# A change to a kernel

A Trainium2 kernel in raw Bass. Each change is traced through the code before it is run; then its result is given, and at the end why.

## The inputs

From the reference program:

~~~python
D_MODEL = 1024
BATCH = 1
SEQ = 128
DEPTH = 4
DEC_BATCH = 1
DEC_SEQ = 256
PAST_LEN = 128
GRID_W = 64
N_MIXERS = 4
N_LAYERS_POOL = (DEPTH + 3) // 4
N_LAYERS_SSD = (DEPTH + 2) // 4
N_LAYERS_CONV = (DEPTH + 1) // 4
N_LAYERS_ATTN = DEPTH // 4
N_MOD = 6
EPS = 1e-6
POOL_WINDOWS = (2, 4, 8, 16)
POOL_GROUP = D_MODEL // len(POOL_WINDOWS)
SSD_D_INNER = 2 * D_MODEL
SSD_HEAD_DIM = 64
SSD_HEADS = SSD_D_INNER // SSD_HEAD_DIM
SSD_GROUPS = 8
SSD_STATE = 128
SSD_CONV = 3
SSD_CHUNK = 128
SSD_GN = SSD_GROUPS * SSD_STATE
SSD_CONV_DIM = SSD_D_INNER + 2 * SSD_GN
SSD_IN_DIM = SSD_D_INNER + SSD_CONV_DIM + 2 * SSD_HEADS
CONF_KERNEL = 31
ATTN_HEADS = 8
ATTN_KV_HEADS = 2
ATTN_HEAD_DIM = 128
ROPE_THETA = 10000.0
Q_BLOCK = 128
FFN_DIM = 2816
FFN_CONV = 3
kernel_name = 'hybrid_diffusion_prefix_trunk_step'
~~~

The reference program's inputs, by name, type and shape:

~~~text
x_prompt: float32 [1, 128, 1024]
x_sample: float32 [1, 256, 1024]
state_ssd: float32 [1, 1, 2, 32, 64, 128]
cache_k: float32 [1, 1, 128, 2, 128]
cache_v: float32 [1, 1, 128, 2, 128]
c: float32 [1, 1024]
c_ctx: float32 [1024]
w_mod: float32 [4, 1024, 6144]
b_mod: float32 [4, 6144]
norm_g: float32 [4, 4, 1024]
pool_w: float32 [1, 4, 256, 256]
pool_scale: float32 [1, 1024]
ssd_w_in: float32 [1, 1024, 6208]
ssd_conv_w: float32 [1, 3, 4096]
ssd_conv_b: float32 [1, 4096]
ssd_dt_bias: float32 [1, 2, 32]
ssd_a_log: float32 [1, 2, 32]
ssd_d: float32 [1, 2, 32]
ssd_norm_g: float32 [1, 2048]
ssd_w_out: float32 [1, 2048, 1024]
conf_w_in: float32 [1, 1024, 2048]
conf_b_in: float32 [1, 2048]
conf_dw: float32 [1, 31, 1024]
conf_dw_b: float32 [1, 1024]
conf_ln_g: float32 [1, 1024]
conf_ln_b: float32 [1, 1024]
conf_w_out: float32 [1, 1024, 1024]
conf_b_out: float32 [1, 1024]
attn_w_qkv: float32 [1, 1024, 1536]
attn_q_g: float32 [1, 128]
attn_k_g: float32 [1, 128]
attn_w_o: float32 [1, 1024, 1024]
ffn_w_in: float32 [4, 1024, 5632]
ffn_dw: float32 [4, 3, 5632]
ffn_dw_b: float32 [4, 5632]
ffn_w_out: float32 [4, 2816, 1024]
~~~

## The kernel

This version passes the check below. Parts that the changes do not touch are left out, as marked.

~~~python
from contextlib import ExitStack
import numpy as np
import concourse.bass as bass
from concourse import mybir
F32 = mybir.dt.float32
F32R = mybir.dt.float32r
BF16 = mybir.dt.bfloat16
ALU = mybir.AluOpType
ACT = mybir.ActivationFunctionType
AX = mybir.AxisListType
P = 128
D = 1024
KD = D // P
# ... lines 14 to 27 left out
INNER = 2048
SSD_HEADS, HEAD = 32, 64
GROUPS, STATE = 8, 128
HPG = SSD_HEADS // GROUPS
GW = HPG * HEAD
KI = INNER // P
CONV_TILES = KI + 2 * GROUPS
# ... lines 35 to 41 stand in the diff
CGAP_AT = [REACH, 2 * REACH + 1 + CTX]
CONVOLVED = CGAP - TAPS31 + 1
CONV_DVE = 3
CONV_PE = KD - CONV_DVE
# ... lines 46 to 57 left out
C_DWB, C_LNG, C_LNB, C_ALL = (C_BIN + k * KD for k in (2, 3, 4, 5))
AH, AKV, AD = 8, 2, 128
REP = AH // AKV
PAST = 128
# ... lines 62 to 66 left out
A_COS, A_SIN, A_PERM, A_G, A_V, A_ALL = 0, LAT, 2 * LAT, 2 * LAT + AD, 2 * LAT + AD + 2, 2 * LAT + AD + 2 + AKV * AD
SLOTS = 4
# ... lines 69 to 99 left out
        s.n0, s.conv0 = n, conv
# ... lines 101 to 114 left out
    slot, uses, before, last, count = [], [], [], {}, {}
# ... lines 116 to 124 left out
def build_trunk(nc, a, out):
    lin, order, owner, dve_at = plan()
    phases, mod_slot, mod_uses, mod_before = mod_plan()
    chunks = len(owner)
    with ExitStack() as ctx:
        def sb(name, shape, dt=F32, stack=ctx):
            return stack.enter_context(nc.sbuf_tensor(name, shape, dt))
        def sem(name):
            return ctx.enter_context(nc.semaphore(name))
# ... lines 134 to 137 left out
        stage = sb("stage", [P, 2, KD, P])
        raw = sb("raw", [P, SLOTS, WIDE])
        w_hi = sb("w_hi", [P, SLOTS, WIDE], F32R)
        w_lo = sb("w_lo", [P, SLOTS, WIDE], F32R)
# ... lines 142 to 147 stand in the diff
        tri = sb("tri", [P, 2, P])
        modc = sb("modc", [P, 2, 6, 2, KD])
        coef = sb("coef", [P, 2, 4, 2, KD])
        gains = sb("gains", [P, DEPTH, 4, KD])
# ... lines 152 to 184 left out
        with ExitStack() as part:
            mod_y = []
            for i, count in enumerate((2, 3, 2)):
                with ExitStack() as under:
                    m = sb(f"mod_y{i}", [P, count, 2 * D], F32, under)
                mod_y += [(m, k) for k in range(count)]
                sb(f"mod_y_under{i}", [P, KI, COLS], F32, part)
        with ExitStack() as part:
            zt = sb("zt", [P, KI, COLS], F32, part)
# ... lines 194 to 202 stand in the diff
            y_lo = sb("y_lo", [P, KI, COLS], F32R, part)
        with ExitStack() as part:
            conf_tab = sb("conf_tab", [P, C_ALL], F32, part)
            linear_half = sb("linear_half", [P, HALF_SLOTS, COLS], F32, part)
# ... lines 207 to 230 left out
        g_hi, g_lo = g[:, :, 0, :], g[:, :, 1, :]
        flat_mod = mod_raw[:, :, :].rearrange("p s n -> p (s n)")
        flat_gb = gb[:, :, :].rearrange("p s n -> p (s n)")
        flat_wk = wk[:, :, :].rearrange("p s n -> p (s n)")
# ... lines 235 to 250 stand in the diff
        ln_sq = flat_wk[:, 0:4 * CONVOLVED].rearrange("p (s n) -> p s n", s=4)
        ln_std = flat_stage[:, 0:CONVOLVED]
        ln_inv = flat_stage[:, 512:512 + CONVOLVED]
        pair = [ctx.enter_context(nc.psum_tensor(f"pair{i}", [P, 1024], F32)) for i in range(4)]
        def bank(i):
            return pair[i // 2][:, i % 2 * 512:(i % 2 + 1) * 512]
# ... lines 257 to 270 left out
        w_loaded = [sem(f"w_loaded{i}") for i in range(SLOTS)]
# ... lines 272 to 314 left out
        z_dt = sem("z_dt")
        dt_pe = sem("dt_pe")
        dt_act = sem("dt_act")
        xbc_ready = sem("xbc_ready")
        s_turned = sem("s_turned")
        s_copied = sem("s_copied")
# ... lines 321 to 330 stand in the diff
        s_taken = sem("s_taken")
        s_y = sem("s_y")
        s_out = sem("s_out")
        state_loaded = [sem(f"state_loaded{i}") for i in range(2)]
# ... lines 335 to 408 left out
        def steps():
            for g in range(GROUPS):
                for c in range(3):
                    yield g, c, 3 * g + c, 2 * g + c - 1
# ... lines 413 to 418 stand in the diff
            return [(0, 1), (0,), (1,)][c]
        def units():
            for h in range(AH):
                for c in range(3):
# ... lines 423 to 442 left out
        class Chain:
            def __init__(self, engine, semaphore):
                self.engine, self.sem, self.n = engine, semaphore, 0
            def did(self, ins):
                ins.then_inc(self.sem, 1)
                self.n += 1
                return self.n
            def wait(self, n=None):
                self.engine.wait_ge(self.sem, self.n if n is None else n)
        @block.sync
        def _(sp):
# ... lines 454 to 460 left out
            def load_to(n):
                while done[0] < n:
                    m = done[0]
                    s = owner[m]
                    if m >= SLOTS:
                        sp.wait_ge(w_low_pool, m - SLOTS + 1)
                        sp.wait_ge(w_low_dve, dve_at[m - SLOTS])
                    sp.dma_start(raw[:, m % SLOTS, 0:s.width], a[s.name][m - s.n0]).then_inc(w_loaded[m % SLOTS], 16)
                    done[0] += 1
            def load_gate(t):
# ... lines 471 to 473 left out
                sp.dma_start(gb[:, :, :].rearrange("p s n -> p (s n)"),
                             rows_dram[2 + t:3 + t, :].broadcast_to([P, 2 * D])).then_inc(gb_loaded, 16)
# ... lines 476 to 482 left out
            sp.dma_start(rowc[:, :], a["pool_scale"].broadcast_to([P, D])).then_inc(loaded0, 16)
# ... lines 484 to 489 left out
            for r in range(2):
                sp.wait_ge(row_stored[r], 16)
                sp.dma_start(row0[:, r, :, :].rearrange("p s n -> p (s n)"),
                             rows_dram[r:r + 1, :].broadcast_to([P, 2 * D])).then_inc(row0_loaded, 16)
# ... lines 494 to 611 left out
        def _(pool):
            done = [0]
            def low_to(n):
                while done[0] < min(n, chunks):
                    m = done[0]
                    w = low_split(owner[m])
                    pool.wait_ge(w_rounded, m + 1)
                    pool.tensor_tensor(w_lo[:, m % SLOTS, 0:w], raw[:, m % SLOTS, 0:w],
                                       w_hi[:, m % SLOTS, 0:w].bitcast(F32), ALU.subtract).then_inc(w_low_pool, 1)
                    done[0] += 1
            def unit_low(t, c):
                e, cols = event(t, c), slice(AT[c], AT[c] + P)
                pool.wait_ge(h_hi_ready, e + 1)
                pool.tensor_tensor(h_lo[:, 0:4, cols], stage[:, e % 2, 0:4, :], h_hi[:, 0:4, cols].bitcast(F32),
                                   ALU.subtract).then_inc(h_lo_pool, 1)
# ... lines 627 to 633 left out
            pool.memset(ident[:, :], 0.0).then_inc(consts, 1)
# ... lines 635 to 638 left out
            pool.memset(tri[:, :, :], 1.0).then_inc(tri_init, 1)
            pool.memset(ones[:, :], 1.0).then_inc(consts, 1)
            pool.wait_ge(consts, 4)
            pool.wait_ge(tri_init, 1)
            for d in range(2):
                sign = -1 if d else 1
                pool.affine_select(out=tri[:, d, :], in_=tri[:, d, :], compare_op=ALU.is_ge, fill=0.0, base=0,
                                   pattern=[[sign, P]], channel_multiplier=-sign).then_inc(consts, 1)
# ... lines 647 to 653 stand in the diff
                        h0 = d * SSD_HEADS + g * HPG
                        ins = pool.tensor_tensor(x_end[:, d, :].rearrange("p (h q) -> p h q", h=HPG), xt,
# ... lines 656 to 668 stand in the diff
                            cs = c_scaled[v % 2][:, d, :].rearrange("p (h i) -> p h i", h=HPG)
                            c0 = AT[c]
                            pool.tensor_tensor(cs, cs, xbc[:, KI + GROUPS + g, c0:c0 + P].unsqueeze(1).broadcast_to(
                                [P, HPG, P]), ALU.mult).then_inc(s_cs, 1)
# ... lines 673 to 679 stand in the diff
                        pool.tensor_tensor(ssd_sum, ssd_sq[:, 0, :], ssd_sq[:, 1, :], ALU.add).then_inc(y_sq_added, 1)
# ... lines 681 to 686 stand in the diff
                pool.wait_ge(mod_used, end_pieces(3)[-1] + 1)
                end = 0
                for k, (_, w, _) in enumerate(STREAMS):
                    pool.memset(glu[:, :, end:CGAP_AT[k]], 0.0)
# ... lines 691 to 699 left out
            def rope_pool():
                n0 = lin["qk"].n0
                pool.wait_ge(attn_loaded, 32)
                for i, t in enumerate(QK_ORDER):
                    low_to(n0 + i + 5)
                    pool.wait_ge(qk_normed, i + 1)
                    to = q_turned[:, t, :] if t < AH else k_all[:, t - AH, PAST:]
                    pool.tensor_tensor(to, qkv[:, t, LAT0:LAT0 + LAT], attn_tab[:, A_COS:A_COS + LAT],
                                       ALU.mult).then_inc(qk_cos, 1)
            low_to(lin["pool"].n0 + 2)
            transition(0, lin["ffn_in0"].n0)
# ... lines 711 to 717 stand in the diff
                if l == 2:
                    conf_pool()
                    low_to(lin["conf_out"].n0 + KD)
                    transition(4, lin["ffn_in2"].n0)
                if l == 3:
                    rope_pool()
                    low_to(lin["attn_out"].n0 + KD)
# ... lines 725 to 729 left out
        def _(act):
            done = [0]
            def round_to(n):
                while done[0] < min(n, chunks):
                    m = done[0]
                    w = owner[m].width
                    act.wait_ge(w_loaded[m % SLOTS], 16 * (m // SLOTS + 1))
                    if m >= SLOTS:
                        act.wait_ge(w_used, m - SLOTS + 1)
                    act.activation(w_hi[:, m % SLOTS, 0:w], raw[:, m % SLOTS, 0:w], ACT.Copy).then_inc(w_rounded, 1)
                    done[0] += 1
            def root(i):
                act.wait_ge(ssq_ready, i + 1)
                act.activation(std[:, i:i + 1], ssq[:, i:i + 1], ACT.Sqrt, scale=1.0 / D,
                               bias=eps_col[:, 0:1]).then_inc(std_ready, 1)
# ... lines 745 to 765 left out
            def unit_stage(t, c):
# ... lines 767 to 774 left out
                for k in range(4):
                    ins = act.activation(stage[:, e % 2, k, :], pair[3][:, k * P:(k + 1) * P], ACT.Identity,
                                         scale=coef[:, l % 2, part, s, k:k + 1],
                                         bias=modc[:, l % 2, SHIFT1 if part else SHIFT0, s, k:k + 1])
                ins.then_inc(stage_act, 1)
            def unit_high(t, c):
# ... lines 781 to 783 left out
                act.activation(h_hi[:, :, cols], stage[:, e % 2, :, :], ACT.Copy).then_inc(h_hi_ready, 1)
# ... lines 785 to 800 left out
            def copy_row(r):
# ... lines 802 to 804 left out
                act.activation(grow[:, r % 2, :], ROW_BANK[0:16, 0:P], ACT.Copy).then_inc(row_copied, 1)
# ... lines 806 to 808 left out
            def ffn_in(l):
                s = lin[f"ffn_in{l}"]
                p0 = l * PAIRS
                for j in range(FFN_TILES):
                    c, pr = s.conv0 + j, j // 2
                    if j % 2 == 0 and j:
                        act.wait_ge(gate_ready, p0 + pr)
                        act.activation(g_hi[:, pr - 1, :], gate[:, (pr - 1) % 2, :], ACT.Copy).then_inc(g_hi_ready, 1)
                    act.wait_ge(w_used, s.n0 + j + 1)
                    act.activation(acc[:, j % 4, :], tile_bank(j)[:, 0:COLS], ACT.Identity, scale=taps[:, l, j, 1:2],
                                   bias=taps[:, l, j, 3:4]).then_inc(acc_ready, 1)
# ... lines 820 to 826 left out
                act.activation(g_hi[:, PAIRS - 1, :], gate[:, (PAIRS - 1) % 2, :], ACT.Copy).then_inc(g_hi_ready, 1)
            def ssd_conv():
                s = lin["ssd_conv"]
                for j in range(CONV_TILES):
                    act.wait_ge(w_used, s.n0 + j + 1)
                    act.activation(xbc[:, j, :], tile_bank(j)[:, 0:COLS], ACT.Identity, scale=ssd_taps[:, j, 1:2],
                                   bias=ssd_taps[:, j, 3:4]).then_inc(acc_ready, 1)
# ... lines 834 to 846 left out
            def dt_prepare():
                act.activation(rowc[:, 960:1024], dt_rows[:, 1, :], ACT.Exp).then_inc(dt_act, 1)
                act.wait_ge(w_used, lin["ssd_dt"].n0 + 1)
                act.activation(dt_columns, bank(7)[0:NDT, 0:COLS], ACT.Copy).then_inc(evac, 1)
                round_to(lin["ssd_dt"].n0 + 5)
                z_evac(0)
                act.wait_ge(z_dt, 3)
# ... lines 854 to 891 stand in the diff
                    act.wait_ge(yz_ready, m + 1)
                    if m >= 4:
                        act.wait_ge(y_sq_added, m - 4 if m > 4 else 1)
# ... lines 895 to 901 stand in the diff
            def conf_mix():
                s = lin["conf_in"]
                act.wait_ge(conf_loaded, 16)
                def conv_evac(k):
                    m = CONV_DVE + k
                    act.wait_ge(pe_tap, k + 1)
                    act.activation(convolved[:, m, :], bank(4 + k % 2)[:, 0:CONVOLVED], ACT.Identity,
                                   bias=conf_tab[:, C_DWB + m:C_DWB + m + 1]).then_inc(pe_conv, 1)
# ... lines 910 to 938 left out
                act.activation(ln_std, bank(7)[:, 0:CONVOLVED], ACT.Sqrt, scale=1.0 / D,
                               bias=eps_col[:, 0:1]).then_inc(ln_std_ready, 1)
                for m in range(KD + 1):
                    if m < KD:
                        act.wait_ge(ln_scaled, m + 1)
                        act.activation(convolved[:, m, :], convolved[:, m, :], ACT.Silu,
                                       scale=conf_tab[:, C_LNG + m:C_LNG + m + 1],
                                       bias=conf_tab[:, C_LNB + m:C_LNB + m + 1]).then_inc(mid_ready, 1)
# ... lines 947 to 952 left out
            def qk_mix():
                s = lin["qk"]
                for i in range(QK + 1):
# ... lines 956 to 965 left out
                    if i:
# ... lines 967 to 969 left out
                        act.activation(qk_std[:, (i - 1) % 2, :], bank(6 + (i - 1) % 2)[:, 0:COLS], ACT.Sqrt, scale=1.0 / AD,
                                       bias=eps_col[:, 0:1]).then_inc(qk_std_ready, 1)
# ... lines 972 to 979 left out
            def attn_act():
                for u in range(3 * AH + 3):
                    if u < 3 * AH:
# ... lines 983 to 987 left out
                        act.activation(prob[:, u % 2, 0:w], bank(u % 2)[:, 0:w], ACT.Exp, scale=SCALE,
                                       bias=neg_max[:, u % 2:u % 2 + 1], accum_out=row_sum[:, u % 2:u % 2 + 1]
# ... lines 990 to 1051 left out
        def _(vec):
            ch = Chain(vec, dve)
            done = [0]
            units_made = [0]
            def low_to(n):
                while done[0] < min(n, chunks):
                    m = done[0]
                    s = owner[m]
                    w0, w1 = low_split(s), s.width
                    if w0 < w1:
                        vec.wait_ge(w_rounded, m + 1)
                        vec.tensor_tensor(w_lo[:, m % SLOTS, w0:w1], raw[:, m % SLOTS, w0:w1],
                                          w_hi[:, m % SLOTS, w0:w1].bitcast(F32), ALU.subtract).then_inc(w_low_dve, 1)
                    done[0] += 1
# ... lines 1066 to 1100 left out
            def weigh(t, c):
                e, s = event(t, c), STREAM[c]
                to = wk[:, e % 2, :]
# ... lines 1104 to 1168 left out
            def ffn_in(l):
                s = lin[f"ffn_in{l}"]
                p0 = l * PAIRS
                for j in range(FFN_TILES):
# ... lines 1173 to 1175 left out
                    vec.scalar_tensor_tensor(out=acc[:, j % 4, 1:COLS], in0=b[:, 0:COLS - 1], scalar=taps[:, l, j, 0:1],
                                             in1=acc[:, j % 4, 1:COLS], op0=ALU.mult, op1=ALU.add).then_inc(tap_first, 1)
                    if j % 2 == 0 and j:
                        vec.wait_ge(g_hi_ready, p0 + pr)
                        vec.tensor_tensor(g_lo[:, pr - 1, :], gate[:, (pr - 1) % 2, :], g_hi[:, pr - 1, :].bitcast(F32),
                                          ALU.subtract).then_inc(g_lo_ready, 1)
                    vec.wait_ge(tap_first, c + 1)
                    vec.scalar_tensor_tensor(out=acc[:, j % 4, 0:COLS - 1], in0=b[:, 1:COLS], scalar=taps[:, l, j, 2:3],
                                             in1=acc[:, j % 4, 0:COLS - 1], op0=ALU.mult, op1=ALU.add).then_inc(conv_done, 1)
# ... lines 1185 to 1191 left out
                vec.tensor_tensor(g_lo[:, PAIRS - 1, :], gate[:, (PAIRS - 1) % 2, :], g_hi[:, PAIRS - 1, :].bitcast(F32),
                                  ALU.subtract).then_inc(g_lo_ready, 1)
            def ssd_conv():
                s = lin["ssd_conv"]
                for j in range(CONV_TILES):
# ... lines 1197 to 1199 left out
                    vec.scalar_tensor_tensor(out=xbc[:, j, 1:COLS], in0=b[:, 0:COLS - 1], scalar=ssd_taps[:, j, 0:1],
                                             in1=xbc[:, j, 1:COLS], op0=ALU.mult, op1=ALU.add).then_inc(tap_first, 1)
                    vec.wait_ge(tap_first, c + 1)
                    vec.scalar_tensor_tensor(out=xbc[:, j, 0:COLS - 1], in0=b[:, 1:COLS], scalar=ssd_taps[:, j, 2:3],
                                             in1=xbc[:, j, 0:COLS - 1], op0=ALU.mult, op1=ALU.add).then_inc(conv_done, 1)
                    low_to(s.n0 + j + 5)
                low_to(lin["ssd_z"].n0 + 4)
            def dt_prepare():
                n = [0]
                def link(ins):
                    n[0] += 1
                    ins.then_inc(z_dt, 1)
                    vec.wait_ge(z_dt, n[0])
                r, v, mag, e, q = (rowc[:, j * 192:(j + 1) * 192] for j in range(5))
                v3 = v.rearrange("p (c h) -> p c h", c=3)
                vec.wait_ge(dt_pe, 1)
# ... lines 1216 to 1219 left out
                vec.wait_ge(dt_act, 2)
                link(vec.tensor_scalar(r, e, 2.0, None, ALU.add))
                link(vec.reciprocal(r, r))
                link(vec.tensor_tensor(r, r, e, ALU.mult))
                link(vec.tensor_tensor(mag, r, r, ALU.mult))
                link(vec.tensor_scalar(q, mag, 1.0 / 15, None, ALU.mult))
                for k in (13, 11, 9, 7, 5, 3):
                    link(vec.scalar_tensor_tensor(out=q, in0=q, scalar=1.0 / k, in1=mag, op0=ALU.add, op1=ALU.mult))
                link(vec.scalar_tensor_tensor(out=q, in0=q, scalar=1.0, in1=r, op0=ALU.add, op1=ALU.mult))
# ... lines 1229 to 1249 stand in the diff
                ch.did(vec.tensor_tensor(skip, skip, ssd_cols[:, 1, :], ALU.add))
                ch.wait()
                def output(g, c, u):
                    vec.wait_ge(s_y, u + 1)
                    c0 = AT[c]
                    for t in range(2):
                        k = 2 * g + t
                        ins = vec.scalar_tensor_tensor(
                            out=xbc[:, k, c0:c0 + P], in0=xbc[:, k, c0:c0 + P], scalar=skip[:, k:k + 1],
                            in1=bank(4 + u % 2)[:, t * P:(t + 1) * P], op0=ALU.mult, op1=ALU.add)
                        if t:
                            ins.then_inc(s_out, 1)
                        else:
                            ch.did(ins)
                def take_state(g, c, u):
                    vec.wait_ge(s_state, u + 1)
                    if c == 0:
                        if g:
                            vec.wait_ge(state_stored, 16 * g)
                        vec.tensor_copy(state_new, bank(6).rearrange("p (d n) -> p d n", d=2)).then_inc(s_taken, 1)
                        return
                    d = c - 1
                    h0 = d * SSD_HEADS + g * HPG
                    if c == 1:
                        vec.wait_ge(state_loaded[g % 2], 16 * (g // 2 + 1))
                    if g:
                        vec.wait_ge(s_y, 3 * g)
                    n = ch.did(vec.tensor_tensor(
                        state1[:, d, :].rearrange("p (h q) -> p h q", h=HPG),
                        state0[:, g % 2, d, :].rearrange("p (h q) -> p h q", h=HPG),
                        full_decay[:, c, h0:h0 + HPG].unsqueeze(2).broadcast_to([P, HPG, HEAD]), ALU.mult))
                    ch.wait(n)
# ... lines 1282 to 1314 stand in the diff
                for step in ALL_STEPS[-SCAN_LAG:]:
                    output(*step[:3])
            def ssd_end():
                n0 = lin["ssd_out"].n0
                vec.wait_ge(s_out, 3 * GROUPS)
                vec.wait_ge(s_y, 3 * GROUPS)
                def y_low(m):
                    vec.wait_ge(y_hi_ready, m + 1)
                    vec.scalar_tensor_tensor(out=y_lo[:, m, :], in0=xbc[:, m, :], scalar=ssd_cols[:, 2, m:m + 1],
                                             in1=y_hi[:, m, :].bitcast(F32), op0=ALU.mult, op1=ALU.subtract
                                             ).then_inc(y_lo_ready, 1)
                for m in range(KI):
# ... lines 1327 to 1334 stand in the diff
                vec.wait_ge(conf_loaded, 16)
                ch.did(vec.tensor_tensor(ident4[:, :], ident[:, 0:LANES], ident[:, LANES:2 * LANES], ALU.add))
                for q in range(2, QUARTER):
                    ch.wait()
                    ch.did(vec.tensor_tensor(ident4[:, :], ident4[:, :], ident[:, q * LANES:(q + 1) * LANES], ALU.add))
                ch.wait()
# ... lines 1341 to 1348 left out
                for group in CONV_GROUPS:
                    size = len(group)
                    base = group[0] * TAPS31
                    for m in group:
                        vec.wait_ge(glu_ready, 1 + 2 * m + 2)
                        vec.tensor_scalar(convolved[:, m, :], glu[:, m, 0:CONVOLVED], conf_tab[:, m * TAPS31:m * TAPS31 + 1],
                                          conf_tab[:, C_DWB + m:C_DWB + m + 1], ALU.mult, ALU.add).then_inc(conf_tap, 1)
                    for k in range(1, TAPS31):
                        for m in group:
                            vec.wait_ge(conf_tap, base + size * (k - 1) + m - group[0] + 1)
                            vec.scalar_tensor_tensor(
                                out=convolved[:, m, :], in0=glu[:, m, k:k + CONVOLVED],
                                scalar=conf_tab[:, m * TAPS31 + k:m * TAPS31 + k + 1],
                                in1=convolved[:, m, :], op0=ALU.mult, op1=ALU.add).then_inc(conf_tap, 1)
                vec.wait_ge(ln_sum, 1)
                for m in range(KD):
                    vec.scalar_tensor_tensor(out=convolved[:, m, :], in0=bank(6)[:, 0:CONVOLVED], scalar=-1.0 / D,
                                             in1=convolved[:, m, :], op0=ALU.mult, op1=ALU.add).then_inc(ln_centred, 1)
# ... lines 1367 to 1383 left out
            def qk_mix():
                n0 = lin["qk"].n0
                vec.wait_ge(attn_loaded, 32)
                def rotate(i):
# ... lines 1388 to 1393 left out
                    to = q_turned[:, t, :] if t < AH else k_all[:, t - AH, PAST:]
                    vec.wait_ge(qk_cos, i + 1)
                    vec.wait_ge(qk_sin, i + 1)
                    vec.tensor_tensor(to, to, rot_sin[:, i % 2, :], ALU.add).then_inc(qk_turned, 1)
# ... lines 1398 to 1497 left out
        def _(ten):
# ... lines 1499 to 1501 left out
            def mod_piece(p):
# ... lines 1503 to 1507 left out
                to = mod_bank(i)
                for k in range(2):
                    for q in range(4):
                        ins = ten.matmul(to[32 * q:32 * q + 32, :], cond32[:, 2 * j + k, :], w[:, k, :, q, :],
                                         start=j == 0 and k == 0, stop=j == MOD_PIECES - 1 and k == 1,
                                         skip_group_check=True)
# ... lines 1514 to 1558 left out
            def out_part(hi, lo, k, n, c, first, last):
                cols = slice(AT[c], AT[c] + P)
                for half in range(2):
                    to = bank(2 * c + half)
# ... lines 1563 to 1611 left out
            def z_tiles(first, last):
                z = lin["ssd_z"]
                for m in range(first, last):
# ... lines 1615 to 1619 left out
                    tile(z_bank(m)[:, 0:COLS], z.n0 + m, P, slice(0, COLS)).then_inc(w_used, 1)
            def dt_prepare():
                dt = lin["ssd_dt"]
                chunk_ready(dt.n0)
                tile(bank(7)[0:NDT, 0:COLS], dt.n0, NDT, slice(0, COLS)).then_inc(w_used, 1)
                z_tiles(0, 1)
                ten.wait_ge(evac, EVAC_DT + 1)
                for c in range(3):
                    ins = ten.transpose(bank(6)[:, c * NDT:(c + 1) * NDT], dt_columns[:, AT[c]:AT[c] + P],
# ... lines 1629 to 1676 stand in the diff
                        ten.wait_ge(s_copied, u - 1)
                    b = bank(u % 2)
                    cols = slice(c0, c0 + P)
                    ten.transpose(b[:, 0:P], xbc[:, KI + g, cols], ident[:, :])
                    for t in range(2):
                        ten.transpose(b[:, (t + 1) * P:(t + 2) * P], xbc[:, 2 * g + t, cols], ident[:, :])
                    ten.matmul(b[:, 3 * P:], xbc[:, KI + g, cols], xbc[:, KI + GROUPS + g, cols],
                               start=True, stop=True).then_inc(s_turned, 1)
# ... lines 1685 to 1703 stand in the diff
                for j in range(CONV_TILES):
                    if j >= 4:
                        ten.wait_ge(conv_done, conv.conv0 + j - 3)
                    in_tile(conv, j, 1)
# ... lines 1708 to 1710 left out
                def ready(k):
                    ten.wait_ge(y_lo_ready, k + 1)
                    if k == KI - TAIL:
                        ten.wait_ge(y_sq_added, KI - 1)
                        for c in range(3):
                            ins = ten.matmul(bank(6)[:, c:c + 1], ssd_sum[:, AT[c]:AT[c] + P], ones[:, 0:1], start=True,
                                             stop=True, skip_group_check=True)
                        ins.then_inc(y_sum, 1)
# ... lines 1719 to 1725 stand in the diff
                in_start(3)
                def conv(k):
                    if k >= 2:
                        ten.wait_ge(pe_conv, k - 1)
# ... lines 1730 to 1769 left out
            def attn():
# ... lines 1771 to 1831 left out
                def values(h, c, u):
# ... lines 1833 to 1836 left out
                    if c:
                        rows = [attn_tab[:, A_V + kv.start:A_V + kv.stop], v_rows[:, 1, kv], v_rows[:, 2, kv]]
                    else:
                        rows = [v_rows[:, 0, kv]]
# ... lines 1841 to 1859 left out
            def pool_mix():
# ... lines 1861 to 1870 left out
                for k in range(KD):
# ... lines 1872 to 1874 left out
                    ten.matmul(bank(6 + k % 2)[:, 0:LAT0], h_rows[:, 0, ks], pool_m[:, g, 0:LAT0], start=True, stop=True,
                               skip_group_check=True)
# ... lines 1877 to 1886 left out
                for c in range(3):
# ... lines 1888 to 1892 left out
                    for g in range(4):
                        to = pair[c][:, g * 256:(g + 1) * 256]
# ... lines 1895 to 1943 left out
def lay_out(i):
# ... lines 1945 to 1968 left out
    halves = [t for p in range(KD) for t in (p, KD + p)]
# ... lines 1970 to 2016 left out
~~~

## The check

Each version is built for the chip and then run in the instruction-level simulator with its race detector on. The run must end, and the outputs must be finite and agree with the reference within bounds. A version can fail by a data race, a semaphore race, a deadlock, NaN or inf, wrong values, a read of memory that it has not written, or a refusal by the build. The simulator fills memory that was never written with NaN and refuses most reads of bytes that still belong to an earlier tile.

## Change 1, to the kernel above

~~~diff
--- before.py
+++ after.py
@@ -35,7 +35,10 @@
 NDT = 2 * SSD_HEADS
 SCAN_LAG = 2
 SCAN_SLOTS = SCAN_LAG + 1
-DT_DVE = 20
+DT_ADT = 18
+DT_DVE = DT_ADT + 2
+FAR = 2.0 ** 100
+DT_LEAST = 1e-37
 TAPS31 = 31
 REACH = TAPS31 // 2
 CGAP = REACH + CTX + REACH + 1 + LAT + REACH
@@ -142,6 +145,9 @@
         mod_raw = sb("mod_raw", [P, 2, 2 * D])
         gb = sb("gb", [P, 2, D])
         rowc = sb("rowc", [P, D])
+        with ExitStack() as part:
+            cum_rows = sb("cum_rows", [P, 3, P], F32R, part)
+            head_row = sb("head_row", [P, NDT], F32R, part)
         junk = sb("junk", [P, D], BF16)
         ident = sb("ident", [P, P])
         ones = sb("ones", [P, P])
@@ -194,9 +200,9 @@
             xbc = sb("xbc", [P, CONV_TILES, COLS], F32, part)
             state0 = sb("state0", [P, 2, 2, GW], F32, part)
             dtv = sb("dtv", [P, 3, NDT], F32, part)
-            adt = sb("adt", [P, 3, NDT], F32, part)
-            neg_cum = sb("neg_cum", [P, 3, NDT], F32, part)
-            back_cum = sb("back_cum", [P, 3, SSD_HEADS], F32, part)
+            shift = sb("shift", [P, 3, NDT], F32, part)
+            ident_r = sb("ident_r", [P, P], F32R, part)
+            outside = sb("outside", [P, 2, P], F32R, part)
         with ExitStack() as part:
             y_hi = sb("y_hi", [P, KI, COLS], F32R, part)
             sb("y_between", [P, KI, COLS], F32, part)
@@ -235,16 +241,17 @@
         flat_stage = stage[:, :, :, :].rearrange("p s k n -> p (s k n)")
         def by_dir(ap):
             return ap.rearrange("p (d n) -> p d n", d=2)
-        decay = [by_dir(flat_mod[:, k * 1024:(k + 1) * 1024]) for k in range(SCAN_SLOTS)]
+        decay = [flat_mod[:, k * 512:(k + 1) * 512] for k in range(SCAN_SLOTS)]
+        decay_back = [flat_mod[:, 1536 + k * 512:2048 + k * 512] for k in range(2)]
         c_scaled = [by_dir(flat_mod[:, 3072:4096]), by_dir(flat_gb[:, 1024:2048])]
-        turned = flat_gb[:, 0:1024].rearrange("p (u n) -> p u n", u=2)
-        x_dt = [by_dir(flat_wk[:, k * 512:(k + 1) * 512]) for k in range(SCAN_SLOTS)]
+        turned = [flat_gb[:, 0:512], flat_gb[:, 512:1024], flat_wk[:, 0:512]]
+        adt = flat_wk[:, 512:704].rearrange("p (c h) -> p c h", c=3)
+        log_dt = flat_wk[:, 704:896]
         x_end = by_dir(flat_wk[:, 1536:2048])
         state_new = by_dir(flat_stage[:, 0:512])
         to_end = flat_stage[:, 512:704].rearrange("p (c h) -> p c h", c=3)
         full_decay = flat_stage[:, 704:896].rearrange("p (c h) -> p c h", c=3)
         state1 = by_dir(flat_stage[:, 896:1408])
-        cb_mask = by_dir(flat_stage[:, 1408:1664])
         dt_columns = flat_stage[0:NDT, 1408:1408 + COLS]
         ssd_sq = flat_wk[:, 0:4 * COLS].rearrange("p (s n) -> p s n", s=4)
         ssd_sum = flat_stage[:, 0:COLS]
@@ -321,10 +328,10 @@
         s_cum = sem("s_cum")
         s_cexp = sem("s_cexp")
         s_seg = sem("s_seg")
-        s_seg_back = sem("s_seg_back")
+        s_sum = sem("s_sum")
+        s_rows = sem("s_rows")
         s_exp = sem("s_exp")
         s_w = sem("s_w")
-        s_xdt = sem("s_xdt")
         s_xend = sem("s_xend")
         s_cs = sem("s_cs")
         s_state = sem("s_state")
@@ -413,6 +420,8 @@
         ALL_STEPS = list(steps())
         def z_bank(m):
             return bank((2, 3, 7)[m % 3])
+        def seg_bank(u, d):
+            return bank((2, 3, 7)[(2 * u + d) % 3])
         def latent_step(v):
             return 3 * (v // 2) + 1 + v % 2
         def state_dirs(c):
@@ -647,7 +656,7 @@
             def scan_pool():
                 for g, c, u, v in steps():
                     pool.wait_ge(s_copied, u + 1)
-                    xt = turned[:, u % 2, P:P + GW].rearrange("p (h q) -> p h q", h=HPG)
+                    xt = turned[u % SCAN_SLOTS][:, P:P + GW].rearrange("p (h q) -> p h q", h=HPG)
                     if u:
                         pool.wait_ge(s_state, u)
                     for d in state_dirs(c):
@@ -656,13 +665,6 @@
                                                  to_end[:, c, h0:h0 + HPG].unsqueeze(2).broadcast_to([P, HPG, HEAD]),
                                                  ALU.mult)
                     ins.then_inc(s_xend, 1)
-                    if u >= SCAN_SLOTS:
-                        pool.wait_ge(s_y, u - SCAN_SLOTS + 1)
-                    for d in range(2):
-                        h0 = d * SSD_HEADS + g * HPG
-                        pool.tensor_tensor(x_dt[u % SCAN_SLOTS][:, d, :].rearrange("p (h q) -> p h q", h=HPG), xt,
-                                           dtv[:, c, h0:h0 + HPG].unsqueeze(2).broadcast_to([P, HPG, HEAD]),
-                                           ALU.mult).then_inc(s_xdt, 1)
                     if c:
                         for d in range(2):
                             pool.wait_ge(s_cexp, 2 * v + d + 1)
@@ -673,7 +675,7 @@
             def ssd_end():
                 n0 = lin["ssd_out"].n0
                 for m in range(KI):
-                    low_to(n0 + min(m + 3, KI))
+                    low_to(n0 + SLOTS + max(0, m - 6) // 2)
                     pool.wait_ge(y_sq_ready, m + 1)
                     if m == 1:
                         pool.wait_ge(state_stored, 16 * GROUPS)
@@ -681,6 +683,7 @@
                     elif m:
                         pool.wait_ge(y_sq_added, m - 1)
                         pool.tensor_tensor(ssd_sum, ssd_sum, ssd_sq[:, m % 4, :], ALU.add).then_inc(y_sq_added, 1)
+                low_to(n0 + KI)
             def conf_pool():
                 n0 = lin["conf_in"].n0
                 wait_out(pool, 3, 2)
@@ -711,7 +714,7 @@
             for l in range(DEPTH):
                 if l == 1:
                     low_to(lin["ssd_out"].n0 + SLOTS)
-                    pool.wait_ge(z_dt, DT_DVE)
+                    pool.wait_ge(dt_act, 5)
                     scan_pool()
                     ssd_end()
                     transition(2, lin["ffn_in1"].n0)
@@ -854,38 +857,34 @@
                 act.activation(rowc[:, 576:768], rowc[:, 384:576], ACT.Exp, scale=-1.0).then_inc(dt_act, 1)
                 for m in range(1, KI):
                     z_evac(m)
-                act.wait_ge(z_dt, DT_DVE - 1)
-                act.activation(to_end, to_end, ACT.Exp).then_inc(dt_act, 1)
-                act.activation(full_decay, full_decay, ACT.Exp).then_inc(dt_act, 1)
+                    if m == 3:
+                        act.wait_ge(z_dt, DT_ADT + 1)
+                        act.activation(log_dt, log_dt, ACT.Ln).then_inc(dt_act, 1)
+                    if m == 6:
+                        act.wait_ge(z_dt, DT_DVE)
+                        act.activation(to_end, to_end, ACT.Exp).then_inc(dt_act, 1)
+                        act.activation(full_decay, full_decay, ACT.Exp).then_inc(dt_act, 1)
+                        act.wait_ge(dt_pe, 3)
+                        act.activation(cum_rows[:, :, :], bank(4)[:, 0:3 * P].rearrange("p (c i) -> p c i", c=3),
+                                       ACT.Copy).then_inc(dt_act, 1)
             def scan_act():
                 for g, c, u, v in steps():
-                    act.wait_ge(s_turned, u + 1)
-                    if u >= 2:
-                        act.wait_ge(s_state, u - 1)
-                        act.wait_ge(s_xdt, 2 * (u - 1))
-                        act.wait_ge(s_w, 2 * (u - 2) + 2)
-                    act.activation(turned[:, u % 2, :], bank(u % 2), ACT.Copy).then_inc(s_copied, 1)
                     if c:
                         if v >= 2:
                             act.wait_ge(s_y, latent_step(v - 2) + 1)
                         for d in range(2):
                             act.wait_ge(s_cum, 2 * u + d + 1)
-                            act.activation(c_scaled[v % 2][:, d, :], bank(2 + d), ACT.Exp).then_inc(s_cexp, 1)
-                    if u >= SCAN_SLOTS:
-                        act.wait_ge(s_y, u - SCAN_SLOTS + 1)
-                    act.wait_ge(s_cum, 2 * u + 2)
-                    for h in range(HPG):
-                        hs = slice(h * P, (h + 1) * P)
-                        ins = act.activation(decay[u % SCAN_SLOTS][:, 1, hs], bank(3)[:, hs], ACT.Relu, scale=-1.0,
-                                             bias=back_cum[:, c, g * HPG + h:g * HPG + h + 1])
-                    ins.then_inc(s_seg_back, 1)
+                            act.activation(c_scaled[v % 2][:, d, :], seg_bank(u, d), ACT.Exp).then_inc(s_cexp, 1)
                     for d in range(2):
-                        if d:
-                            act.wait_ge(s_seg_back, u + 1)
-                        else:
-                            act.wait_ge(s_seg, u + 1)
-                        w = decay[u % SCAN_SLOTS][:, d, :]
-                        act.activation(w, w, ACT.Exp, scale=-1.0 if d else 1.0).then_inc(s_exp, 1)
+                        act.wait_ge(s_seg, 2 * u + d + 1)
+                        if d and u >= 2:
+                            act.wait_ge(s_sum, u - 1)
+                        to = decay_back[u % 2] if d else seg_bank(u, 0)
+                        for h in range(HPG):
+                            hs = slice(h * P, (h + 1) * P)
+                            col = d * SSD_HEADS + g * HPG + h
+                            ins = act.activation(to[:, hs], seg_bank(u, d)[:, hs], ACT.Exp, bias=shift[:, c, col:col + 1])
+                        ins.then_inc(s_exp, 1)
             def ssd_end():
                 n0 = lin["ssd_out"].n0
                 for m in range(KI):
@@ -895,7 +894,8 @@
                     act.activation(ssd_sq[:, m % 4, :], xbc[:, m, :], ACT.Square).then_inc(y_sq_ready, 1)
                     act.activation(y_hi[:, m, :], xbc[:, m, :], ACT.Identity, scale=ssd_cols[:, 2, m:m + 1]
                                    ).then_inc(y_hi_ready, 1)
-                    round_to(n0 + min(m + 3, KI))
+                    round_to(n0 + SLOTS + max(0, m - 6) // 2)
+                round_to(n0 + KI)
                 act.wait_ge(y_sum, 1)
                 act.activation(ssd_std[:, :], bank(6)[:, 0:3], ACT.Sqrt, scale=1.0 / INNER,
                                bias=eps_col[:, 0:1]).then_inc(ssd_std_ready, 1)
@@ -1229,21 +1229,32 @@
                 link(vec.tensor_scalar(v, v, 0.0, None, ALU.max))
                 flat_dt = dtv[:, :, :].rearrange("p c h -> p (c h)")
                 link(vec.scalar_tensor_tensor(out=flat_dt, in0=q, scalar=2.0, in1=v, op0=ALU.mult, op1=ALU.add))
-                link(vec.scalar_tensor_tensor(out=adt[:, :, :], in0=rowc[:, 960:1024].unsqueeze(1).broadcast_to([P, 3, NDT]),
+                link(vec.scalar_tensor_tensor(out=adt, in0=rowc[:, 960:1024].unsqueeze(1).broadcast_to([P, 3, NDT]),
                                               scalar=-1.0, in1=dtv[:, :, :], op0=ALU.mult, op1=ALU.mult))
-                assert n[0] == DT_DVE - 2
+                assert n[0] == DT_ADT
+                link(vec.tensor_scalar(log_dt, flat_dt, DT_LEAST, None, ALU.max))
+                halves = ident[:, :].rearrange("p (d r h) -> p d r h", d=2, r=2)
+                ch.did(vec.tensor_tensor(head_row[:, :].rearrange("p (d h) -> p d h", d=2), halves[:, :, 0, :],
+                                         halves[:, :, 1, :], ALU.add))
+                ch.did(vec.tensor_copy(ident_r[:, :], ident[:, :]))
+                ch.did(vec.tensor_scalar(outside[:, :, :], tri[:, :, :], 1.0, FAR, ALU.subtract, ALU.mult))
                 low_to(lin["ssd_z"].n0 + 6)
                 vec.wait_ge(dt_pe, 2)
                 cum = bank(5)[:, 0:192].rearrange("p (c h) -> p c h", c=3)
                 total = bank(5)[:, 192:384].rearrange("p (c h) -> p c h", c=3)
-                ch.did(vec.tensor_scalar(neg_cum[:, :, :], cum, -1.0, None, ALU.mult))
+                vec.wait_ge(dt_act, 3)
                 ch.did(vec.tensor_copy(full_decay, total))
-                ch.did(vec.tensor_copy(back_cum[:, :, :], cum[:, :, SSD_HEADS:]))
+                ch.did(vec.scalar_tensor_tensor(out=shift[:, :, :], in0=cum, scalar=-1.0,
+                                                in1=log_dt.rearrange("p (c h) -> p c h", c=3), op0=ALU.mult, op1=ALU.add))
                 ch.wait()
-                link(vec.tensor_tensor(to_end, full_decay, neg_cum[:, :, :], ALU.add))
+                link(vec.tensor_tensor(to_end, full_decay, shift[:, :, :], ALU.add))
+                low_to(lin["ssd_z"].n0 + 10)
+                vec.wait_ge(dt_act, 6)
+                for d in range(2):
+                    low_rows = slice((2 * d + 1) * SSD_HEADS, (2 * d + 2) * SSD_HEADS)
+                    vec.tensor_tensor(cum_rows[low_rows, :, :], bank(4)[low_rows, 0:3 * P].rearrange("p (c i) -> p c i", c=3),
+                                      cum_rows[low_rows, :, :].bitcast(F32), ALU.subtract).then_inc(s_rows, 1)
                 low_to(lin["ssd_out"].n0 + SLOTS)
-                vec.wait_ge(dt_act, 4)
-                link(vec.tensor_tensor(to_end, to_end, dtv[:, :, :], ALU.mult))
                 assert n[0] == DT_DVE
             def scan_dve():
                 skip = ssd_cols[:, 0, :]
@@ -1282,33 +1293,20 @@
                     vec.tensor_tensor(state1[:, d, :], state1[:, d, :], bank(6)[:, d * GW:(d + 1) * GW],
                                       ALU.add).then_inc(s_taken, 1)
                 for g, c, u, v in steps():
+                    vec.wait_ge(s_turned, u + 1)
+                    if u >= SCAN_SLOTS:
+                        vec.wait_ge(s_y, u - SCAN_SLOTS + 1)
+                    vec.tensor_copy(turned[u % SCAN_SLOTS], bank(u % 2)).then_inc(s_copied, 1)
                     if u:
                         take_state(*ALL_STEPS[u - 1][:3])
+                    vec.wait_ge(s_exp, 2 * u + 2)
+                    vec.tensor_tensor(seg_bank(u, 0), seg_bank(u, 0), decay_back[u % 2], ALU.add).then_inc(s_sum, 1)
+                    vec.wait_ge(s_sum, u + 1)
                     vec.wait_ge(s_copied, u + 1)
-                    if u:
-                        vec.wait_ge(s_w, 2 * u)
-                    for d in range(2):
-                        ch.did(vec.tensor_tensor(cb_mask[:, d, :], turned[:, u % 2, P + GW:], tri[:, d, :], ALU.mult))
-                    masks = ch.n
-                    if u >= SCAN_SLOTS:
-                        vec.wait_ge(s_y, u - SCAN_SLOTS + 1)
-                    vec.wait_ge(s_cum, 2 * u + 1)
-                    if c:
-                        vec.wait_ge(s_cexp, 2 * v + 1)
-                    for h in range(HPG):
-                        col = g * HPG + h
-                        ins = vec.tensor_scalar(decay[u % SCAN_SLOTS][:, 0, h * P:(h + 1) * P], bank(2)[:, h * P:(h + 1) * P],
-                                                neg_cum[:, c, col:col + 1], 0.0, ALU.add, ALU.min)
-                        if h == HPG - 1:
-                            ins.then_inc(s_seg, 1)
-                        else:
-                            ch.did(ins)
-                    ch.wait(masks)
-                    for d in range(2):
-                        vec.wait_ge(s_exp, 2 * u + d + 1)
-                        w = decay[u % SCAN_SLOTS][:, d, :].rearrange("p (h i) -> p h i", h=HPG)
-                        vec.tensor_tensor(w, w, cb_mask[:, d, :].unsqueeze(1).broadcast_to([P, HPG, P]),
-                                          ALU.mult).then_inc(s_w, 1)
+                    vec.tensor_tensor(decay[u % SCAN_SLOTS].rearrange("p (h i) -> p h i", h=HPG),
+                                      seg_bank(u, 0).rearrange("p (h i) -> p h i", h=HPG),
+                                      turned[u % SCAN_SLOTS][:, P + GW:].unsqueeze(1).broadcast_to([P, HPG, P]),
+                                      ALU.mult).then_inc(s_w, 1)
                     if u >= SCAN_LAG:
                         output(*ALL_STEPS[u - SCAN_LAG][:3])
                 take_state(*ALL_STEPS[-1][:3])
@@ -1327,8 +1325,9 @@
                     vec.tensor_tensor(xbc[:, m, :], xbc[:, m, :], zt[:, m, :], ALU.mult).then_inc(yz_ready, 1)
                     if m:
                         y_low(m - 1)
-                    low_to(n0 + min(m + 3, KI))
+                    low_to(n0 + SLOTS + max(0, m - 6) // 2)
                 y_low(KI - 1)
+                low_to(n0 + KI)
                 vec.wait_ge(ssd_std_ready, 1)
                 vec.reciprocal(ssd_inv[:, :], ssd_std[:, :]).then_inc(ssd_inv_ready, 1)
             def conf_mix():
@@ -1629,48 +1628,60 @@
                                         ident[0:NDT, 0:NDT])
                 ins.then_inc(dt_pe, 1)
                 z_tiles(1, 4)
-                ten.wait_ge(z_dt, DT_DVE - 2)
+                ten.wait_ge(z_dt, DT_ADT)
                 cum = bank(5)[:, 0:192].rearrange("p (c h) -> p c h", c=3)
                 for d in range(2):
                     hs = slice(d * SSD_HEADS, (d + 1) * SSD_HEADS)
                     ten.matmul(cum[:, :, hs], tri[:, d, :], adt[:, :, hs], start=True, stop=True, skip_group_check=True)
-                ten.matmul(bank(5)[:, 192:384], ones[:, :], adt[:, :, :].rearrange("p c h -> p (c h)"),
+                ten.matmul(bank(5)[:, 192:384], ones[:, :], adt.rearrange("p c h -> p (c h)"),
                            start=True, stop=True, skip_group_check=True).then_inc(dt_pe, 1)
+                for c in range(3):
+                    for d in range(2):
+                        hs = slice(d * SSD_HEADS, (d + 1) * SSD_HEADS)
+                        for rows in range(2 * d, 2 * d + 2):
+                            ins = ten.matmul(bank(4)[rows * SSD_HEADS:(rows + 1) * SSD_HEADS, c * P:(c + 1) * P],
+                                             adt[:, c, hs], tri[:, d, :], start=True, stop=True, skip_group_check=True)
+                ins.then_inc(dt_pe, 1)
                 z_tiles(4, KI)
                 ten.wait_ge(evac, EVAC_Z + KI)
             def scan_pe():
-                def output(g, c, u, v):
-                    if u >= 2:
-                        ten.wait_ge(s_out, u - 1)
-                    ten.wait_ge(s_w, 2 * u + 2)
-                    ten.wait_ge(s_xdt, 2 * u + 2)
-                    if c:
-                        ten.wait_ge(s_cs, 2 * v + 2)
-                        ten.wait_ge(s_taken, 3 * g + 3)
-                        ten.wait_ge(state_loaded[g % 2], 16 * (g // 2 + 1))
+                def output(g, c, u, v, heads):
+                    if heads[0] == 0:
+                        if u >= 2:
+                            ten.wait_ge(s_out, u - 1)
+                        ten.wait_ge(s_w, u + 1)
+                        ten.wait_ge(s_copied, u + 1)
+                        if c:
+                            ten.wait_ge(s_cs, 2 * v + 2)
+                            ten.wait_ge(s_taken, 3 * g + 3)
+                            ten.wait_ge(state_loaded[g % 2], 16 * (g // 2 + 1))
                     b = bank(4 + u % 2)
-                    for h in range(HPG):
+                    for h in heads:
                         o = b[HEAD * (h % 2):HEAD * (h % 2 + 1), h // 2 * P:(h // 2 + 1) * P]
                         hs, ws = slice(h * HEAD, (h + 1) * HEAD), slice(h * P, (h + 1) * P)
-                        terms = [(x_dt[u % SCAN_SLOTS][:, d, hs], decay[u % SCAN_SLOTS][:, d, ws]) for d in range(2)]
+                        terms = [(turned[u % SCAN_SLOTS][:, P + h * HEAD:P + (h + 1) * HEAD], decay[u % SCAN_SLOTS][:, ws])]
                         if c:
                             for d in range(2):
                                 st = state0[:, g % 2, d, hs] if d == c - 1 else state1[:, d, hs]
                                 terms.append((st, c_scaled[v % 2][:, d, ws]))
                         for n, (lhs, rhs) in enumerate(terms):
                             ins = ten.matmul(o, lhs, rhs, start=n == 0, stop=n == len(terms) - 1)
-                    ins.then_inc(s_y, 1)
+                    if heads[-1] == HPG - 1:
+                        ins.then_inc(s_y, 1)
+                def outside_of(u, d):
+                    ten.matmul(seg_bank(u, d), ident_r[:, :], outside[:, d, :].unsqueeze(1).broadcast_to([P, HPG, P]),
+                               start=False, stop=True, skip_group_check=True).then_inc(s_seg, 1)
                 def states(c, u):
                     ten.wait_ge(s_copied, u + 1)
                     ten.wait_ge(s_xend, u + 1)
                     if u:
                         ten.wait_ge(s_taken, u)
                     for d in state_dirs(c):
-                        ins = ten.matmul(bank(6)[:, d * GW:(d + 1) * GW], turned[:, u % 2, 0:P], x_end[:, d, :],
+                        ins = ten.matmul(bank(6)[:, d * GW:(d + 1) * GW], turned[u % SCAN_SLOTS][:, 0:P], x_end[:, d, :],
                                          start=True, stop=True, skip_group_check=True)
                     ins.then_inc(s_state, 1)
                 ten.wait_ge(xbc_ready, CONV_TILES)
-                ten.wait_ge(z_dt, DT_DVE)
+                ten.wait_ge(s_rows, 2)
                 for g, c, u, v in steps():
                     c0 = AT[c]
                     if u >= 2:
@@ -1685,19 +1696,25 @@
                     if u:
                         states((u - 1) % 3, u - 1)
                     for d in range(2):
-                        if u:
-                            ten.wait_ge((s_seg, s_seg_back)[d], u)
+                        i = 2 * u + d - 3
+                        if i >= 0:
+                            ten.wait_ge(s_exp if i % 2 else s_w, i + 1 if i % 2 else i // 2 + 1)
                         for h in range(HPG):
                             col = d * SSD_HEADS + g * HPG + h
-                            ins = ten.matmul(bank(2 + d)[:, h * P:(h + 1) * P],
-                                             adt[:, c, col:col + 1].broadcast_to([P, P]), tri[:, d, :],
-                                             start=True, stop=True, skip_group_check=True)
+                            ins = ten.matmul(seg_bank(u, d)[:, h * P:(h + 1) * P], head_row[:, col:col + 1].broadcast_to([P, P]),
+                                             cum_rows[:, c, :], start=h == 0, stop=False, skip_group_check=True)
                         ins.then_inc(s_cum, 1)
-                    if u >= SCAN_LAG:
-                        output(*ALL_STEPS[u - SCAN_LAG])
+                        if not c:
+                            outside_of(u, d)
+                    for d in range(2):
+                        if u >= SCAN_LAG:
+                            output(*ALL_STEPS[u - SCAN_LAG], range(2 * d, 2 * d + 2))
+                        if c:
+                            ten.wait_ge(s_cexp, 2 * v + d + 1)
+                            outside_of(u, d)
                 states(2, 3 * GROUPS - 1)
                 for step in ALL_STEPS[-SCAN_LAG:]:
-                    output(*step)
+                    output(*step, range(HPG))
             def ssd():
                 conv = lin["ssd_conv"]
                 in_start(1)
@@ -1719,7 +1736,7 @@
                 def free(c):
                     ten.wait_ge(s_out, 3 * GROUPS)
                     ten.wait_ge(s_taken, 3 * GROUPS)
-                    ten.wait_ge(s_exp, 6 * GROUPS)
+                    ten.wait_ge(s_w, 3 * GROUPS)
                 out_product(sums, 2, y_hi, y_lo, ready, free)
             def conf():
                 s = lin["conf_in"]
~~~

### Trace

1. The diff in order.
   - Constants: `DT_ADT = 18`, `DT_DVE = 20`, `FAR`, `DT_LEAST`.
   - `cum_rows` and `head_row` are laid under `junk`. `shift`, `ident_r` and `outside` replace `adt`, `neg_cum` and `back_cum`.
   - Views of `mod_raw`, `gb` and `wk`: one-direction `decay`, `decay_back`, three `turned`, and `adt`/`log_dt` in `wk`. `cb_mask` and `x_dt` go.
   - Semaphores: `s_seg_back` and `s_xdt` go, `s_sum` and `s_rows` come. `seg_bank` rotates banks 2, 3, 7.
   - Pool: the x_dt products go, the start gate becomes `dt_act` 5, and low_to in ssd_end changes.
   - ACT: Ln, the exps and the `cum_rows` copy move into the z loop; exp takes a bias and runs on a masked bank; the turned copy leaves.
   - DVE: log clamp, `shift`, low rows, turned copy, sum, a single product.
   - PE: bank 4 rows, F32R segment matmuls, the mask matmul, split output.

2. Space. `cum_rows` is 3·128·4 = 1536 B and `head_row` 256 B, together 1792 B under `junk`'s 2048 B. The SSD overlay loses 768+768+384 = 1920 B and gains 768+512+1024 = 2304 B, a growth of 384 B. The total cannot be formed. `y_hi`, `y_between` and `y_lo` span 48·COLS elements per partition, exactly `zt` plus `xbc`, so the new tensors after `dtv` are not under them.

3. Views. `decay` covers 0:1536 of `mod_raw`, `decay_back` 1536:2560, `c_scaled[0]` 3072:4096. In `wk`: turned[2] 0:512, adt 512:704, log_dt 704:896, x_end 1536:2048. All are disjoint. The users of `junk` are left out. Its aliases are first written after the layer 1 convolution and last read by PE at u=23, before the output product that transition 2 needs.

4. Is every new operand written before use? DVE writes `head_row`, `ident_r`, `outside` and `shift` through `ch.did`, then `ch.wait()`, and later increments `s_rows`; PE has `ten.wait_ge(s_rows, 2)`. ACT reads `shift` after `z_dt` 20, which follows that ch.wait. Closed.

5. Counts in dt_prepare. `link` reaches 18 at adt, 19 at the clamp, 20 at to_end. ACT waits 19 before Ln and 20 before the exps. `dt_act`: 1 and 2 old, 3 Ln, 4 to_end, 5 full_decay, 6 cum_rows. DVE waits 3 before reading `log_dt` and 6 before the low rows. Pool's 5 covers `to_end`.

6. Does dt_prepare deadlock? PE runs z tiles 1..3, waits z_dt 18, makes dt_pe 2 and 3, then tiles 4 on. DVE's low_to(z+6) precedes its wait for Ln, so chunks 4 and 5 have low parts. After to_end it does low_to(z+10) and then waits for dt_act 6, which ACT gives after z_evac(6); chunk 6 needs a low part that this low_to supplies. Rounding chunk 9 needs chunk 5 used, which is reachable. The rounding inside z_evac is left out; the printed start, `round_to(lin["ssd_dt"].n0 + 5)`, equals z+4. No cycle shows.

7. Bank 4. Rows 0 and 1 (partitions 0:64) hold the forward cum twice, rows 2 and 3 the backward cum. ACT copies all to F32R; DVE replaces partitions 32:64 and 96:128 by the remainder. `head_row` column d·32+h has ones at d·64+h and d·64+32+h, so the product is hi+lo for that head. Column position 96 for M=32 is a legal tile. Several `start=True` calls in one quadrant are complete single groups; the Trainium skill's PSUM page says first_mm clears bits, not data. Output u=0 reuses bank 4 only after s_rows 2.

8. The segment group. Is the mask added to all four heads? `start=h == 0` clears the bank's bits; h=1..3 find them clear and overwrite, setting them. `outside_of` with start=False then adds over 512 columns. The Trainium skill's PSUM page gives exactly this idiom for disjoint columns. `outside` is (tri−1)·2^100: zero inside, −2^100 outside, so exp gives 0. For c>0, `c_scaled` reads the unmasked bank and PE waits `s_cexp` 2v+d+1 before adding. Closed.

9. Values. exp(cum_i − cum_j + log dt_j) equals the decay times dt. Both directions are summed, then multiplied by CB, and x is taken unscaled from `turned`. That equals the two old terms. to_end = total − cum + log dt, so its exp includes dt and the removed product is not missed. The clamp 1e-37 keeps Ln finite. The diagonal is in both masks, as before.

10. Bank rotation. Item i = 2u+d. At u=0, items 0 and 1 take banks 2 and 3 with no wait; `EVAC_Z + KI` closed the z banks. At u=1: item 2 in bank 7 has i−3 = −1, so no wait; item 3 in bank 2 waits s_w 1, after DVE's last read of item 0. At u=2: item 4 in bank 3 waits s_exp 2, item 5 in bank 7 waits s_w 2. At u=23: item 46 waits s_exp 44, item 47 waits s_w 23. Each names the last reader.

11. Deadlock in the scan? PE at u needs s_w u from DVE's trip u−1. That needs s_exp 2u, from ACT, from s_seg 2u, all given in PE's trip u−1. DVE's trip u needs s_turned u+1, given early, s_y u−2, given in PE trip u−1, and s_state u, given by `states` before the segments. Output of step 3g+1 runs in trip 3g+3 and needs s_taken 3g+3; DVE takes step 3g+2 early in that same trip. Pool needs s_copied, s_state u and s_cexp. No cycle.

12. Slot reuse. turned[u%3] is rewritten at u+3 after s_y u+1; PE's output of u follows its `states(u)`, which waited s_xend for Pool's read. decay_back[u%2] waits s_sum u−1. decay[u%3] is written after s_y u−2. DVE's own RAW pairs wait on s_sum and s_copied. The VectorE page's warning about same-engine reads after writes is met.

13. Operands. The DVE sum and product each have one PSUM and one SBUF input; PSUM writes are 4-byte. The mask matmul has a 2-D [128,512] output and a moving [128,4,128] pattern of 512 elements; the element counts match, and the Trainium skill does not say the ranks must.

14. ssd_end. All three engines use n0+4+max(0,m−6)//2: m=8 gives 5, m=15 gives 8, then 16. Rounding chunk 4 needs chunk 0 used, whose y_lo is already issued. The old bound reached 16 at m=13, so the new one is looser against the y_sq_added gate. The PE `free` wait, s_w 24, equals its total.

15. Weighing. No printed line leaves a race, a cycle or an unwritten read. The riskiest access is the exp in place in `seg_bank(u, 0)` followed by PE's reuse, closed by `ten.wait_ge(s_exp if i % 2 else s_w, ...)`. What remains is the builder's view of the mixed-rank matmul, the 384 B and hidden `junk` users. The forecast is a pass.

Verdict before the run: it passes the check (chance of passing: 77 in 100).

### Result

The version passed the check.

## Why change 1 passed

A near version produced NaN or inf:

~~~text
NonfiniteError: dt.float32@pair1_set+640:[[1024, 128], [1, 128]]_acted has 2775 nonfinite elements, 16.937255859375%
~~~

From that version to this one:

~~~diff
--- before.py
+++ after.py
@@ -1703,5 +1703,5 @@
                             col = d * SSD_HEADS + g * HPG + h
                             ins = ten.matmul(seg_bank(u, d)[:, h * P:(h + 1) * P], head_row[:, col:col + 1].broadcast_to([P, P]),
-                                             cum_rows[:, c, :], start=True, stop=False, skip_group_check=True)
+                                             cum_rows[:, c, :], start=h == 0, stop=False, skip_group_check=True)
                         ins.then_inc(s_cum, 1)
                         if not c:
~~~

The easiest place to break is the segment bank, because four heads and a mask share its 512 columns. Each head fills 128 columns, then `outside_of` adds the mask with `start=False`. The line that keeps this right is `cum_rows[:, c, :], start=h == 0, stop=False`. The PSUM skill page states the deciding rule: a first matmul clears the written bits of the whole bank in its quadrants, not the data, and a later one without the flag adds where the bit is set and overwrites where it is clear. With the flag on head 0 only, heads 1 to 3 overwrite and set their bits, so the mask is added in all four.

With `start=True` on every head, only head 3 keeps its bits. The mask then overwrites heads 0 to 2, leaving zero inside the triangle in place of the cumulative sum. ACT computes exp of `shift` alone, which is minus the cumulative sum plus log dt, and that can overflow. The message fits: `pair1_set+640` is column 128 of bank 3, so head 1, and 2775 of 128·128 = 16384 elements is 16.937 %. Which step filled the bank is not named; likely u=0, d=1, the scan's first use of bank 3.

The trace in hindsight. The forecast was right. Step 8 decided it: it asked whether the mask is added to all four heads and closed on `start=h == 0` with the PSUM page's bit rule, which is what the near version breaks. Step 15 ranked the in-place exp and bank reuse as riskiest; the near run points to the shared bits instead. Step 3 rested on left-out users of `junk`, and step 6 on the left-out body of `z_evac`. The result settles, for the build and simulator, the mixed-rank mask matmul, the 384 B of growth and those hidden users; the chip was not run.

To carry over. When a later matmul without the start flag adds one term across a PSUM bank filled in several column pieces, check that only the first piece carries `start=True`; each further start clears the written bits of the earlier pieces, and the added term overwrites them.
